# MLP up-projection: reordered Winograd products, staged operand building from held PSUM banks, and deferred stores with a later pool close before the down-projection

A Trainium2 kernel in Tile, reviewed for correctness before it was run.

## The reference

~~~python
import math
import jax, jax.numpy as jnp
from jax import lax
import numpy as np
D_MODEL = 1024
BATCH = 1
SEQ = 1024
DEPTH = 1
CHUNK = 64
MIX_WIDTH = D_MODEL
POOL_WIDTH = D_MODEL // 2
POOL_GROUPS = 4
POOL_GROUP_DIM = POOL_WIDTH // POOL_GROUPS
POOL_WINDOWS = (2, 4, 8, 16)
GDN_WIDTH = MIX_WIDTH - POOL_WIDTH
GDN_HEADS = 4
GDN_HEAD_DIM = GDN_WIDTH // GDN_HEADS
CONV_WIDTH = 4
D_FF = 4 * D_MODEL
EPS = 1e-6
IN_WIDTH = POOL_WIDTH + 4 * GDN_WIDTH + 2 * GDN_HEADS
kernel_name = "hybrid_pool_gdn_trunk"
def rms_norm(x, w):
    xf = x.astype(jnp.float32)
    y = xf * lax.rsqrt(jnp.mean(xf * xf, axis=-1, keepdims=True) + EPS)
    return (y * w.astype(jnp.float32)).astype(x.dtype)
def l2_norm(t):
    return t * lax.rsqrt(jnp.sum(t * t, axis=-1, keepdims=True) + EPS)
def pool_mixer(u, w_pool, pool_scale):
    B, S, _ = u.shape
    uf = u.astype(jnp.float32)
    cs = jnp.cumsum(uf, axis=1)
    count = jnp.arange(1, S + 1, dtype=jnp.float32)[None, :, None]
    outs = []
    for g, w in enumerate(POOL_WINDOWS):
        sl = slice(g * POOL_GROUP_DIM, (g + 1) * POOL_GROUP_DIM)
        c = cs[..., sl]
        prev = jnp.pad(c, ((0, 0), (w, 0), (0, 0)))[:, :S]
        mean = (c - prev) / jnp.minimum(count, float(w))
        outs.append(mean - uf[..., sl])
    pooled = jnp.stack(outs, axis=2).astype(u.dtype)
    mixed = jnp.einsum('bsgc,gcd->bsgd', pooled, w_pool)
    return mixed.reshape(B, S, POOL_WIDTH) * pool_scale
def causal_conv_silu(x, w):
    C = x.shape[-1]
    y = lax.conv_general_dilated(x, w[:, None, :].astype(x.dtype), window_strides=(1,),
                                 padding=[(CONV_WIDTH - 1, 0)],
                                 dimension_numbers=('NWC', 'WIO', 'NWC'),
                                 feature_group_count=C)
    return jax.nn.silu(y)
def gated_delta_net(q, k, v, z, a, b, a_log, dt_bias, gdn_norm):
    B, S, _ = q.shape
    H, Dh, C = GDN_HEADS, GDN_HEAD_DIM, CHUNK
    N = S // C
    f32 = jnp.float32
    def heads(t):
        return t.astype(f32).reshape(B, N, C, H, Dh).transpose(0, 3, 1, 2, 4)
    def per_head(t):
        return t.reshape(B, N, C, H).transpose(0, 3, 1, 2)
    qh = l2_norm(heads(q)) * (Dh ** -0.5)
    kh = l2_norm(heads(k))
    vh = heads(v)
    beta = per_head(jax.nn.sigmoid(b.astype(f32)))
    g = -jnp.exp(a_log.astype(f32)) * jax.nn.softplus(a.astype(f32) + dt_bias.astype(f32))
    gcum = jnp.cumsum(per_head(g), axis=-1)
    idx = jnp.arange(C)
    incl = idx[:, None] >= idx[None, :]
    strict = idx[:, None] > idx[None, :]
    diff = gcum[..., :, None] - gcum[..., None, :]
    decay_incl = jnp.exp(jnp.where(incl, diff, -jnp.inf))
    decay_strict = jnp.where(strict, decay_incl, 0.0)
    kb = kh * beta[..., None]
    m = jnp.einsum('bhncd,bhnjd->bhncj', kb, kh) * decay_strict
    lhs = jnp.eye(C, dtype=f32) + m
    rhs = jnp.concatenate([vh * beta[..., None], kb * jnp.exp(gcum)[..., None]], axis=-1)
    sol = lax.linalg.triangular_solve(lhs, rhs, left_side=True, lower=True)
    value, k_cumdecay = sol[..., :Dh], sol[..., Dh:]
    attn_inner = jnp.einsum('bhncd,bhnjd->bhncj', qh, kh) * decay_incl
    q_dec = qh * jnp.exp(gcum)[..., None]
    g_last = gcum[..., -1]
    k_dec = kh * jnp.exp(g_last[..., None] - gcum)[..., None]
    def step(state, inp):
        qd, kc, val, ai, kd, gl = inp
        v_new = val - jnp.einsum('bhcd,bhde->bhce', kc, state)
        o = jnp.einsum('bhcd,bhde->bhce', qd, state) + jnp.einsum('bhcj,bhje->bhce', ai, v_new)
        state = state * jnp.exp(gl)[..., None, None] + jnp.einsum('bhcd,bhce->bhde', kd, v_new)
        return state, o
    xs = (jnp.moveaxis(q_dec, 2, 0), jnp.moveaxis(k_cumdecay, 2, 0), jnp.moveaxis(value, 2, 0),
          jnp.moveaxis(attn_inner, 2, 0), jnp.moveaxis(k_dec, 2, 0), jnp.moveaxis(g_last, 2, 0))
    state0 = jnp.zeros((B, H, Dh, Dh), f32)
    _, o = lax.scan(step, state0, xs)
    o = o.transpose(1, 0, 3, 2, 4).reshape(B, S, H, Dh)
    o = o * lax.rsqrt(jnp.mean(o * o, axis=-1, keepdims=True) + EPS) * gdn_norm.astype(f32)
    o = o * jax.nn.silu(z.astype(f32).reshape(B, S, H, Dh))
    return o.reshape(B, S, GDN_WIDTH).astype(q.dtype)
def setup_inputs(seed: int = 0) -> dict:
    key = jax.random.key(seed)
    ks = jax.random.split(key, 16)
    nrm = jax.random.normal
    H, Dh = GDN_HEADS, GDN_HEAD_DIM
    x = nrm(ks[0], (BATCH, SEQ, D_MODEL), jnp.float32)
    norm_mix = 1.0 + 0.02 * nrm(ks[1], (DEPTH, D_MODEL), jnp.float32)
    w_in = nrm(ks[2], (DEPTH, D_MODEL, IN_WIDTH), jnp.float32) * D_MODEL ** -0.5
    conv_w = nrm(ks[3], (DEPTH, CONV_WIDTH, 3 * GDN_WIDTH), jnp.float32) * CONV_WIDTH ** -0.5
    w_pool = nrm(ks[4], (DEPTH, POOL_GROUPS, POOL_GROUP_DIM, POOL_GROUP_DIM), jnp.float32) * POOL_GROUP_DIM ** -0.5
    pool_scale = 1.0 + 0.1 * nrm(ks[5], (DEPTH, POOL_WIDTH), jnp.float32)
    a_log = jnp.log(jax.random.uniform(ks[6], (DEPTH, H), jnp.float32, 1.0, 16.0))
    dt = jnp.exp(jax.random.uniform(ks[7], (DEPTH, H), jnp.float32, math.log(1e-3), math.log(1e-1)))
    dt_bias = dt + jnp.log(-jnp.expm1(-dt))
    gdn_norm = 1.0 + 0.02 * nrm(ks[8], (DEPTH, Dh), jnp.float32)
    w_out = nrm(ks[9], (DEPTH, MIX_WIDTH, D_MODEL), jnp.float32) * MIX_WIDTH ** -0.5
    norm_mlp = 1.0 + 0.02 * nrm(ks[10], (DEPTH, D_MODEL), jnp.float32)
    w_up = nrm(ks[11], (DEPTH, D_MODEL, D_FF), jnp.float32) * D_MODEL ** -0.5
    w_down = nrm(ks[12], (DEPTH, D_FF, D_MODEL), jnp.float32) * D_FF ** -0.5
    norm_final = 1.0 + 0.02 * nrm(ks[13], (D_MODEL,), jnp.float32)
    return {"x": x, "norm_mix": norm_mix, "w_in": w_in, "conv_w": conv_w, "w_pool": w_pool,
            "pool_scale": pool_scale, "a_log": a_log, "dt_bias": dt_bias, "gdn_norm": gdn_norm,
            "w_out": w_out, "norm_mlp": norm_mlp, "w_up": w_up, "w_down": w_down,
            "norm_final": norm_final}
def reference(x, norm_mix, w_in, conv_w, w_pool, pool_scale, a_log, dt_bias, gdn_norm,
              w_out, norm_mlp, w_up, w_down, norm_final):
    P, G, H = POOL_WIDTH, GDN_WIDTH, GDN_HEADS
    h = x
    for l in range(DEPTH):
        u = rms_norm(h, norm_mix[l])
        proj = u @ w_in[l]
        pool_out = pool_mixer(proj[..., :P], w_pool[l], pool_scale[l])
        qkv = causal_conv_silu(proj[..., P:P + 3 * G], conv_w[l])
        z = proj[..., P + 3 * G:P + 4 * G]
        a = proj[..., P + 4 * G:P + 4 * G + H]
        b = proj[..., P + 4 * G + H:P + 4 * G + 2 * H]
        gdn_out = gated_delta_net(qkv[..., :G], qkv[..., G:2 * G], qkv[..., 2 * G:], z, a, b,
                                  a_log[l], dt_bias[l], gdn_norm[l])
        mix = jnp.concatenate([pool_out, gdn_out], axis=-1)
        h = h + mix @ w_out[l]
        u = rms_norm(h, norm_mlp[l])
        h = h + jnp.square(jax.nn.relu(u @ w_up[l])) @ w_down[l]
    return rms_norm(h, norm_final)
_drawn_inputs = setup_inputs
def setup_inputs(seed=0):
    import zlib
    import numpy as np
    out = dict(_drawn_inputs(seed))
    spreads = {}
    factors = {'norm_mix': 3.284,
     'gdn_norm': 20.044,
     'norm_mlp': 11.431,
     'norm_final': 20.313,
     'pool_scale': 2.874}
    for name, (base, spread) in spreads.items():
        noise = np.random.default_rng([zlib.crc32(name.encode()), seed]).standard_normal(out[name].shape)
        drawn = base * np.exp(spread * noise) if base else spread * noise
        out[name] = __import__('jax').numpy.asarray(drawn.astype(out[name].dtype))
    for name, factor in factors.items():
        out[name] = (out[name] * factor).astype(out[name].dtype)
    return out
~~~

## The kernel before

This version passed the check below.

Parts that the change does not touch are left out, as marked.

~~~python
from contextlib import ExitStack
import concourse.bass as bass
import concourse.tile as tile
from concourse import mybir
from concourse._compat import with_exitstack
F32 = mybir.dt.float32
F32R = mybir.dt.float32r
F16 = mybir.dt.float16
AF = mybir.ActivationFunctionType
ALU = mybir.AluOpType
PSUM = bass.MemoryType.PSUM
P = 128
D = 1024
S = 1024
FF = 4096
KT = D // P
NT = S // P
NH = 4
HALF = 512
CH = HALF // P
EPS = 1e-6
@with_exitstack
def hybrid_trunk(ctx, tc, x, norm_mix, w_in, conv_w, w_pool, pool_scale, a_log, dt_bias,
                 gdn_norm, w_out, norm_mlp, w_up, w_down, norm_final, out):
    nc = tc.nc
    V, A, G, T = nc.vector, nc.scalar, nc.gpsimd, nc.tensor
# ... lines 27 to 42 left out
    def opened(**kw):
        c = tc.tile_pool(**kw)
        return c, c.__enter__()
    def close(c):
        c.__exit__(None, None, None)
    const = ctx.enter_context(tc.tile_pool(name="const", bufs=1))
    ws = ctx.enter_context(tc.tile_pool(name="ws", bufs=2))
    big = ctx.enter_context(tc.tile_pool(name="big", bufs=9))
    psa = ctx.enter_context(tc.tile_pool(name="psa", bufs=2, space=PSUM))
    def acc_bank():
        return psa.tile([P, HALF], F32, name="acc", tag="acc")
    def big_tile(nm, shape, dt=F32):
        return big.tile([P] + shape, dt, name=nm, tag="big")
# ... lines 56 to 64 left out
    ident = const.tile([P, P], F32, name="ident")
    G.memset(ident, 1.0)
    G.affine_select(ident, ident, pattern=[[-1, P]], compare_op=ALU.is_equal, fill=0.0, base=0, channel_multiplier=1)
    mhalf = const.tile([P, 4], F32, name="mhalf")
# ... lines 69 to 73 left out
    def turned(nm, *srcs):
        n = sum(src.shape[0] for src in srcs)
        rows = cvp.tile([n, P], F32, name=f"r{nm}", tag="cy")
# ... lines 77 to 80 left out
        return rows, const.tile([P, n], F32, name=nm)
# ... lines 82 to 86 left out
    def work_bank():
        return psg.tile([P, HALF], F32, name="bank", tag="bank")
# ... lines 89 to 92 left out
    def split_w(src, shape, eng, hp=None, ht="wh", lt="wl", bufs=5, rp=None, rbufs=3):
        raw = (rp or ws).tile(shape, F32, name="raw", tag="raw", bufs=rbufs)
        last["load"] = nc.sync.dma_start(out=raw, in_=src)
        hp = hp or ws
        hi = hp.tile(shape, F32R, name=ht, tag=ht, bufs=bufs)
        lo = hp.tile(shape, F32R, name=lt, tag=lt, bufs=bufs)
        A.copy(hi, raw)
        eng.tensor_tensor(lo, raw, hi.bitcast(F32), op=ALU.subtract)
        return hi, lo
    def mm3(acc, wh, wl, mh, ml, first, last, goes_on=False):
        T.matmul(acc, wh, mh, first, False, goes_on)
        T.matmul(acc, wh, ml, False, False, goes_on)
        T.matmul(acc, wl, mh, False, last, goes_on)
    def mm3_steps(acc, wh, wl, mh, ml, first, last):
        T.matmul(acc, wh, mh, start=first, stop=False)
        yield
# ... lines 109 to 112 left out
    def rsqrt(s):
        n = s.shape[-1]
        last["rsqrt"] = G.tensor_tensor(s, s, mhalf[:, :n], op=ALU.pow)
    def rms_rstd(src, junk, st):
        A.activation(junk, src, AF.Square, accum_out=st)
        V.tensor_scalar(st, st, 1.0 / D, EPS, op0=ALU.mult, op1=ALU.add)
        rsqrt(st)
    def rms_tokens(src, xn):
        st = ws.tile([P, 1], F32, name="st", tag="st", bufs=4)
        rms_rstd(src, xn, st)
        V.tensor_scalar(xn, src, st, None, op0=ALU.mult)
    def turn(xs, k, pt, js=range(4)):
        for j in js:
            T.transpose(pt[:, j * P:(j + 1) * P], xs[j][:, k * P:(k + 1) * P], ident)
    def weigh(pt, k, hi, lo, nw):
        A.activation(hi, pt, AF.Copy, scale=nw[:, k:k + 1])
        last["lo"] = V.scalar_tensor_tensor(lo, pt, nw[:, k:k + 1], hi, op0=ALU.mult, op1=ALU.subtract)
    def u_part(i, q):
        return [upp.tile([P, 4, HALF], F32R, name=f"u{m}{i}", tag=f"u{m}", bufs=2) for m in "hl"]
# ... lines 132 to 151 left out
    wv = w_in2.rearrange("(k p) c -> p k c", p=P)
    def in_weights(col, eng):
        return [split_w(wv[:, 2 * b:2 * b + 2, col:col + 256], [P, 2, 256], eng) for b in range(4)]
    first_weights = in_weights(512 + 512, G)
# ... lines 156 to 161 left out
    pscale, gnorm, nmlp = cols[:, 48:52], const.tile([P, 1], F32, name="gnorm"), cols[:, 53:61]
    alog_b = const.tile([P, NH], F32, name="alog_b")
    dtb_b = const.tile([P, NH], F32, name="dtb_b")
    nc.sync.dma_start(out=alog_b, in_=a_log.broadcast_to([P, NH]))
    nc.sync.dma_start(out=dtb_b, in_=dt_bias.broadcast_to([P, NH]))
    wab_r = gp.tile([P, KT, 8], F32, name="wab_r")
    nc.sync.dma_start(out=wab_r, in_=w_in2[:, 2560:2568].rearrange("(k p) c -> p k c", p=P))
    wab = gp.tile([P, KT, 16], F32R, name="wab")
# ... lines 170 to 173 left out
    low_t = cvp.tile([P, P], F32, name="low_t", tag="cy")
    G.memset(low_t, 1.0)
    G.affine_select(low_t, low_t, pattern=[[-1, P]], compare_op=ALU.is_gt, fill=0.0, base=0, channel_multiplier=1)
    u_r = gp.tile([P, P], F32R, name="u_r")
    V.tensor_copy(u_r, low_t)
    ones_f = cvp.tile([P, P], F32, name="ones_f", tag="cy")
    G.memset(ones_f, 1.0)
    ones_r = gp.tile([P, P], F32R, name="ones_r")
    V.tensor_copy(ones_r, ones_f)
    ones_c = gp.tile([P, 1], F32, name="ones_c")
    G.memset(ones_c, 1.0)
    ident_h = gp.tile([P, P], F16, name="ident_h")
    V.tensor_copy(ident_h, ident)
    upto = gp.tile([P, P], F32, name="upto")
    V.tensor_tensor(upto, ones_f, low_t, op=ALU.subtract)
    upto_r = gp.tile([P, P], F32R, name="upto_r")
    V.tensor_copy(upto_r, upto)
    lev = []
    for l in range(7):
        b = 1 << l
        m = gp.tile([P, P], F16, name=f"lev{l}")
# ... lines 195 to 203 left out
    cnt_i = gp.tile([P, 16], mybir.dt.int32, name="cnt_i")
    G.iota(cnt_i, pattern=[[1, 16]], base=1, channel_multiplier=0)
    rcnt = gp.tile([P, 16], F32, name="rcnt")
    V.tensor_copy(rcnt, cnt_i)
    V.reciprocal(rcnt, rcnt)
    chalo = gp.tile([P, 12, 3], F32, name="chalo")
    phalo = gp.tile([P, NH, 16], F32, name="phalo")
# ... lines 211 to 243 left out
    def gates(i, hi, lo, res):
        def small(nm, dt=F32, keep=False):
            return gp.tile(sm, dt, name=f"{nm}{i}" if keep else nm, tag=f"{nm}{i}" if keep else nm)
# ... lines 247 to 250 left out
        abT = cvp.tile([16, HALF], F32, name="abT", tag="cy")
# ... lines 252 to 256 left out
        ab2 = gp.tile([P, CH, 16], F32, name="ab2", tag="ab2")
        A.copy(ab2, pa[:, :CH * 16].rearrange("p (c e) -> p c e", e=16))
        ab = gp.tile([P, CH, 8], F32, name="ab", tag="ab")
# ... lines 260 to 278 left out
        V.tensor_tensor(g_lo, ga, g_hi, op=ALU.subtract)
        A.activation(ge, ab[:, :, 4:8], AF.Exp, scale=-1.0)
        V.tensor_scalar(ge, ge, 1.0, None, op0=ALU.add)
        V.reciprocal(beta, ge)
        yield 6.0
        pg = work_bank()
        n = CH * NH
        for o, w in ((0, u_r), (n, ones_r), (2 * n, upto_r)):
            for first, g in ((True, g_hi), (False, g_lo)):
                T.matmul(pg[:, o:o + n], w, g.rearrange("p c h -> p (c h)"), start=first, stop=not first)
        A.activation(kds, pg[:, 0:n].rearrange("p (c h) -> p c h", h=NH), AF.Exp)
        V.tensor_tensor(kds, kds, beta, op=ALU.mult)
# ... lines 291 to 295 left out
    def conv_silu(i, acc, t, dst):
        cr = cvp.tile([P, 3 + HALF], F32, name="cr", tag="cr")
        if i == 0:
            V.memset(cr[:, 0:3], 0.0)
        else:
            V.tensor_copy(cr[:, 0:3], chalo[:, t, :])
        A.copy(cr[:, 3:], acc)
        if i == 0:
            V.tensor_copy(chalo[:, t, :], cr[:, HALF:HALF + 3])
        cy = cvp.tile([P, HALF], F32, name="cy", tag="cy")
        tap = [cols[:, e * 12 + t:e * 12 + t + 1] for e in range(4)]
        A.activation(cy, acc, AF.Copy, scale=tap[3])
        for e in range(3):
            V.scalar_tensor_tensor(cy, cr[:, e:e + HALF], tap[e], cy, op0=ALU.mult, op1=ALU.add)
        A.activation(dst, cy, AF.Tanh, scale=0.5)
        V.scalar_tensor_tensor(dst, dst, 1.0, cy, op0=ALU.add, op1=ALU.mult)
    def pool_group(i, acc, g, dst):
        w = 2 << g
        W = 16 + HALF
        pr = cvp.tile([P, W], F32, name="pr", tag="cr")
        if i == 0:
            V.memset(pr[:, 0:16], 0.0)
        else:
            V.tensor_copy(pr[:, 0:16], phalo[:, g, :])
        A.copy(pr[:, 16:], acc)
        if i == 0:
            V.tensor_copy(phalo[:, g, :], pr[:, HALF:HALF + 16])
        cur, n = pr, 1
        while n < w:
            nxt = cvp.tile([P, W], F32, name="nxt", tag="cy")
# ... lines 326 to 329 left out
        if i == 0:
            hd = gp.tile([P, 16], F32, name="hd", tag="gr")
            V.tensor_scalar(hd, rcnt, 1.0 / w, None, op0=ALU.max)
            V.tensor_tensor(hd, hd, cur[:, 16:32], op=ALU.mult)
            V.tensor_tensor(pr[:, 16:32], hd, pr[:, 16:32], op=ALU.subtract)
            o = 32
        V.scalar_tensor_tensor(pr[:, o:], cur[:, o:], 1.0 / w, pr[:, o:], op0=ALU.mult, op1=ALU.subtract)
        wr = cvp.tile([P, P], F32, name="wr", tag="wr", bufs=1)
        nc.sync.dma_start(out=wr, in_=w_pool[0, g])
        wgh = cvp.tile([P, P], F32R, name="wgh", tag="wgh", bufs=1)
        wgl = cvp.tile([P, P], F32R, name="wgl", tag="wgl", bufs=1)
        V.tensor_copy(wgh, wr)
        V.tensor_tensor(wgl, wr, wgh, op=ALU.subtract)
        ph = cvp.tile([P, HALF], F32R, name="ph", tag="ph", bufs=1)
        pl = cvp.tile([P, HALF], F32R, name="pl", tag="pl", bufs=1)
        A.copy(ph, pr[:, 16:])
        V.tensor_tensor(pl, pr[:, 16:], ph, op=ALU.subtract)
        yield 8.0 + g
        pp = work_bank()
        mm3(pp, wgh, wgl, ph, pl, True, True)
        A.activation(dst, pp, AF.Copy, scale=pscale[:, g:g + 1])
        done(f"p{i}{g}", 1.5)
    qT, kT, vT, zT, pT = {}, {}, {}, {}, {}
    COL = {"q": (512, qT), "k": (1024, kT), "v": (1536, vT), "z": (2048, zT), "p": (0, pT)}
    def project(i, what, eng, between=None):
        c0, dst = COL[what]
        hi, lo = u[i]
        dst[i] = big_tile(f"{what}T", [NH, HALF])
        for j in range(2):
            if j and between:
                yield from between()
            col = c0 + 256 * j
            wt = first_weights if i == 0 and what == "k" and j == 0 else in_weights(col, eng)
            acc = [acc_bank(), acc_bank()]
            for q in range(2):
                if i == 1 and what == "k" and j == 0:
                    yield f"u1{q}"
                for t in range(2):
                    for k in range(4 * q, 4 * q + 4):
                        wh, wl = (m[:, k % 2, t * P:(t + 1) * P] for m in wt[k // 2])
                        yield from mm3_steps(acc[t], wh, wl, hi[k], lo[k], k == 0, k == KT - 1)
                    if q == 0:
                        continue
                    h = 2 * j + t
                    d = dst[i][:, h, :]
                    if what == "p":
                        start(pool_group(i, acc[t], h, d))
                    elif what == "z":
                        A.activation(d, acc[t], AF.Tanh, scale=0.5)
                        V.scalar_tensor_tensor(d, d, 1.0, acc[t], op0=ALU.add, op1=ALU.mult)
                    else:
                        conv_silu(i, acc[t], "qkv".index(what) * 4 + h, d)
                if i == 0 and what == "p" and j == 1:
                    done(f"u0{q}")
        done(f"{what}{i}", 6.0)
    SLACK = 2.0
    KHOP = 8.0
    gts = {}
    hs = [P, NH, P]
    def bc(m):
        return m.unsqueeze(1).broadcast_to(hs)
    def bcol(m):
        return m.unsqueeze(2).broadcast_to(hs)
    def flat(m):
        return m.rearrange("p h c -> p (h c)")
    def gt(nm, bufs=1, dt=F32, shape=hs, tag=None):
        return gp.tile(shape, dt, name=nm, tag=tag or nm, bufs=bufs)
    def bank():
        return work_bank().rearrange("p (h c) -> p h c", h=NH)
    def mm(acc, lhsT, rhs, start=True, stop=True):
        for h in range(NH):
            T.matmul(acc[:, h, :], lhsT[:, h, :], rhs[:, h, :], start=start, stop=stop)
    def tr(acc, src):
        for h in range(NH):
            T.transpose(acc[:, h, :], src[:, h, :], ident)
    def squares(src, acc):
        junk = gt("junk", dt=F16, shape=[P, P])
        for h in range(NH):
            A.activation(junk, src[:, h, :], AF.Square, accum_out=acc[:, h:h + 1])
    def of_half(m, c):
        return m[c // CH][:, :, (c % CH) * P:(c % CH + 1) * P]
    def prepare(c, r):
        g_hi, g_lo, beta, kds, egl, eg, neg = (m[:, c % CH, :] for m in gts[c // CH])
        rh, rl = gt("rh", dt=F32R), gt("rl", dt=F32R)
        for dst, gg in ((rh, g_hi), (rl, g_lo)):
            for h in range(NH):
                A.activation(dst[:, h, :], upto, AF.Copy, scale=gg[:, h:h + 1].bitcast(F32))
        yield 2.0 * SLACK
        pd, pk = bank(), bank()
# ... lines 419 to 424 left out
        ds = gt("ds", tag="rh")
        G.tensor_tensor(ds, dec, bc(ident), op=ALU.subtract)
        rk = gt("rk", 2, shape=[P, NH])
        squares(pk, rk)
# ... lines 429 to 435 left out
        knT = gt("knT", 2)
        A.copy(knT, pn)
        kd = gt("kd", 2)
        G.tensor_tensor(kd, kn, bcol(kds), op=ALU.mult)
# ... lines 440 to 446 left out
        V.tensor_copy(m1, m)
        G.tensor_tensor(m2, m, m1, op=ALU.subtract)
        V.tensor_tensor(m1, m1, bc(ident_h), op=ALU.add)
        r.update(m1=m1, m2=m2, kd=kd, egl=egl, beta=beta, knT=knT, dec=dec, eg=eg, neg=neg)
        done(f"prepared{c}", 2.5 * SLACK)
    def query(c, r):
# ... lines 453 to 455 left out
        yield 1.0 * SLACK
        pa, ps = bank(), work_bank()
        mm(pa, r["knT"], qc)
        for h in range(NH):
# ... lines 460 to 468 left out
    def invert(c, r):
# ... lines 470 to 474 left out
        yield 1.0 * SLACK
        pt = bank()
        for h in range(NH):
            T.matmul(pt[:, h, :], tt[:, h, :], ident_h, start=True, stop=True)
        A.copy(t, pt)
        yield 0.9 * SLACK
        for l in range(1, 7):
# ... lines 482 to 487 left out
            yield 1.0 * SLACK
            pt, ptt = bank(), bank()
            mm(pt, tt, xx)
            mm(ptt, xx, tt)
            t, tt = gt("t", 3, F16), gt("tt", 3, F16)
            A.copy(t, pt)
            A.copy(tt, ptt)
            if l < 6:
                yield 1.0 * SLACK
        r.update(t=t, tt=tt)
        done(f"inverted{c}", 1.0 * SLACK)
    def correct(c, r):
# ... lines 500 to 504 left out
        ee = gt("ee", dt=F16)
        V.tensor_tensor(ee, bc(ident), pe, op=ALU.subtract)
        yield 1.0 * SLACK
        p1 = bank()
        mm(p1, ee, tt)
        hh = gt("hh", dt=F16)
        V.tensor_tensor(hh, p1, tt, op=ALU.add)
        yield 1.0 * SLACK
        yield f"scan{c - 1}" if c else "v0"
        if c == CH:
            yield "v1"
# ... lines 516 to 520 left out
        v = gt("v")
        A.activation(v, pv, AF.Copy, scale=0.5)
        r.update(v=v, ti=ti)
        done(f"corrected{c}", 1.0 * SLACK)
    state = [None]
    def scan(c, r):
        old = state[0]
        w = r["v"]
        if old is not None:
            pw = bank()
            mm(pw, r["knT"], old)
# ... lines 532 to 538 left out
        y = gt("y")
        A.copy(y, py)
        yield 1.0 * SLACK
        if c < NT - 1:
# ... lines 543 to 545 left out
            if old is None:
                V.tensor_copy(new, pst)
            else:
                for h in range(NH):
                    V.scalar_tensor_tensor(new[:, h, :], old[:, h, :], r["egl"][:, h:h + 1], pst[:, h, :], op0=ALU.mult,
# ... lines 551 to 553 left out
        mm(po, r["at"], y)
        if old is not None:
            pq, on = bank(), gt("on", tag="w")
            mm(pq, of_half(qT, c), old)
            A.copy(on, po)
            for h in range(NH):
                V.scalar_tensor_tensor(on[:, h, :], pq[:, h, :], r["eg"][:, h:h + 1], on[:, h, :], op0=ALU.mult,
# ... lines 561 to 565 left out
        rsqrt(so)
        on = po if old is not None else gt("on", tag="w")
        V.tensor_tensor(on, po, bcol(so), op=ALU.mult)
        done(f"scan{c}", 1.0)
        yield 4.0 * SLACK
        pt = bank()
        tr(pt, on)
        A.activation(of_half(qT, c), pt, AF.Copy, scale=gnorm)
        done(f"o{c}", 1.5)
    made = [{} for _ in range(NT)]
# ... lines 576 to 604 left out
    def second_u(xs):
        for q in range(2):
            yield f"u0{q}"
            th, tl = u_part(1, q)
            for k in range(4):
                pt = work_bank()
                turn(xs, 4 * q + k, pt)
                weigh(pt, 4 * q + k, th[:, k, :], tl[:, k, :], nmix)
                u[1][0].append(th[:, k, :])
                u[1][1].append(tl[:, k, :])
                yield 0.5
            done(f"u1{q}", 1.0)
    wov = w_out2.rearrange("(k p) n -> p k n", p=P)
    ht, pools = [], {}
    def load_h(i):
        for j in range(2):
            t = big_tile("h", [2, D])
            for e in range(2):
                r0 = (CH * i + 2 * j + e) * P
                nc.sync.dma_start(out=t[:, e, :], in_=x2[r0:r0 + P, :])
            ht.extend([t[:, 0, :], t[:, 1, :]])
    def wout_weights(n, ks):
        return [split_w(wov[:, k, n * HALF:(n + 1) * HALF], [P, HALF], V,
                        *((pools["wo"], "woh", "wol", 4) if k >= 4 else ())) for k in ks]
    def gate_out(t):
        i, cs = t // CH, (t % CH) * P
        o = qT[i][:, :, cs:cs + P]
        G.tensor_tensor(o, o, zT[i][:, :, cs:cs + P], op=ALU.mult)
    def out_split(t):
        i, cs = t // CH, (t % CH) * P
        mh = pools["mo"].tile([P, KT, P], F32R, name="mh", tag="mh")
        ml = pools["mo"].tile([P, KT, P], F32R, name="ml", tag="ml")
        for o, src in ((0, pT), (4, qT)):
            A.copy(mh[:, o:o + 4, :], src[i][:, :, cs:cs + P])
            V.tensor_tensor(ml[:, o:o + 4, :], src[i][:, :, cs:cs + P], mh[:, o:o + 4, :], op=ALU.subtract)
        return mh, ml
    def out_proj(t, n, wt, bank, parts=None):
        mh, ml = parts or out_split(t)
        acc = bank()
        for k in range(KT):
            wh, wl = wt[k]
            yield from mm3_steps(acc, mh[:, k, :], ml[:, k, :], wh, wl, k == 0, k == KT - 1)
        hsl = ht[t][:, n * HALF:(n + 1) * HALF]
        V.tensor_tensor(hsl, acc, hsl, op=ALU.add)
# ... lines 649 to 659 left out
    def conv_done():
        for g in range(NH):
            yield f"p1{g}"
        close(cvc)
        pools["moc"], pools["mo"] = opened(name="mo", bufs=2, side="right")
        start(gated(range(CH)))
    def dense():
# ... lines 667 to 685 left out
        wt[0] = wout_weights(0, range(4))
        close(upc)
        pools["woc"], pools["wo"] = opened(name="wo", bufs=2)
        wt[0] += wout_weights(0, range(4, KT))
        load_h(0)
        for n in range(2):
            if n:
                wt[1] = wout_weights(1, range(KT))
            for t in range(CH):
                if not n:
                    yield f"g{t}"
                yield from out_proj(t, n, wt[n], acc_bank, parts)
                parts = None
        load_h(1)
        start(gated(range(CH, NT - 1)))
        for t in range(CH, NT - 1):
            yield f"g{t}"
            yield from out_proj(t, 1, wt[1], acc_bank)
    def norm_v(i, j):
        xn = big_tile("xn2", [2, D])
        for e in range(2):
            rms_tokens(ht[CH * i + 2 * j + e], xn[:, e, :])
        return [xn[:, 0, :], xn[:, 1, :]]
    run(dense())
    xs = norm_v(0, 0) + norm_v(0, 1)
    finish()
    gate_out(NT - 1)
    close(pools["moc"])
    close(gpc)
    pools["moc"], pools["mo"] = opened(name="mo2", bufs=2)
    parts = out_split(NT - 1)
    TH, TL = {}, {}
    u2c, u2p = opened(name="u2", bufs=1, side="right", reuse_waits="tile")
    ub = [P, 4, HALF]
    for i in (1, 2):
        TH[i], TL[i] = (u2p.tile(ub, F32R, name=f"t{m}{i}") for m in "hl")
    R = {21: u2p.tile(ub, F32, name="r21", tag="r21"), 11: big_tile("r11", [4, HALF])}
    w2c, w2p = opened(name="w2", bufs=4, side="right", reuse_waits="tile")
    def whole(g):
        for _ in g:
            pass
    def turn_first(xs):
        for k in range(KT):
            pt = acc_bank() if k < 2 else work_bank()
            turn(xs, k, pt)
            i, j = (1, k) if k < 4 else (2, k - 4)
            weigh(pt, k, TH[i][:, j, :], TL[i][:, j, :], nmlp)
            A.activation(R[11 if k < 4 else 21][:, j, :], pt, AF.Copy, scale=nmlp[:, k:k + 1])
    turn_first(xs)
    whole(out_proj(NT - 1, 1, wt[1], acc_bank, parts))
    wt[0] = [split_w(wov[:, k, :HALF], [P, HALF], V, *((w2p, "w2h", "w2l", 4, w2p, 6) if k >= 4 else (None, "wh", "wl", 5)))
             for k in range(KT)]
    whole(out_proj(4, 0, wt[0], work_bank))
    whole(out_proj(5, 0, wt[0], work_bank))
    ys = norm_v(1, 0)
    whole(out_proj(6, 0, wt[0], work_bank))
    whole(out_proj(7, 0, wt[0], work_bank))
    ys += norm_v(1, 1)
    close(pools["moc"])
    close(pools["woc"])
    close(w2c)
    u3c, u3p = opened(name="u3", bufs=1, side="right", reuse_waits="tile")
    u3 = lambda nm, dt: u3p.tile(ub, dt, name=nm, tag="u3", bufs=6)
    R[12], R[2] = (u3(f"r{n}", F32) for n in (12, 2))
    cpc, cp = opened(name="cp", bufs=9, reuse_waits="tile")
    hdp = ctx.enter_context(tc.tile_pool(name="hd", bufs=1, space=bass.MemoryType.DRAM))
    NPAIR = FF // 256
    NS = NPAIR // 2
    hd = [{i: hdp.tile([P, 2, HALF], F32, name=f"hd{s}_{i}") for i in range(1, 8)} for s in range(NS)]
    wuv = w_up2.rearrange("(k p) f -> p k f", p=P)
    def c_tile(nm):
        return cp.tile([P, HALF], F32, name=nm, tag="c")
    def turn_second(ys):
        R[22] = [c_tile("r22") for _ in range(4)]
        def block(r, j):
            return R[22][j] if r == 22 else R[r][:, j, :]
        for k in range(KT):
            pt = acc_bank() if k < 2 else work_bank()
            turn(ys, k, pt)
            j = k % 4
            A.activation(block(12 if k < 4 else 22, j), pt, AF.Copy, scale=nmlp[:, k:k + 1])
            if k < 4:
                V.tensor_tensor(R[11][:, j, :], R[12][:, j, :], R[11][:, j, :], op=ALU.subtract)
            else:
                V.tensor_tensor(R[2][:, j, :], R[22][j], R[11][:, j, :], op=ALU.subtract)
                G.tensor_tensor(R[12][:, j, :], R[22][j], R[12][:, j, :], op=ALU.subtract)
                G.tensor_tensor(R[21][:, j, :], R[21][:, j, :], R[2][:, j, :], op=ALU.subtract)
        for i, r in ((6, 2), (7, 12), (5, 11), (4, 21), (3, 22)):
            TH[i] = (big_tile(f"th{i}", [4, HALF], F32R) if i in (5, 4) else
                     u2p.tile(ub, F32R, name="th3", tag="r21") if i == 3 else u3(f"th{i}", F32R))
            TL[i] = big_tile("tl3", [4, HALF], F32R) if i == 3 else u3(f"tl{i}", F32R)
            for j in range(4):
                A.copy(TH[i][:, j, :], block(r, j))
                V.tensor_tensor(TL[i][:, j, :], block(r, j), TH[i][:, j, :].bitcast(F32), op=ALU.subtract)
    def split(src, shape, hp, ht, lt, bufs):
        hi = hp.tile(shape, F32R, name=ht, tag=ht, bufs=bufs)
        lo = hp.tile(shape, F32R, name=lt, tag=lt, bufs=bufs)
        A.copy(hi, src)
        V.tensor_tensor(lo, src, hi.bitcast(F32), op=ALU.subtract)
        return hi, lo
    raws, tmp, made2 = {}, {}, set()
    def up_load(p):
        raws[p] = big_tile("wu", [KT, 256])
        nc.sync.dma_start(out=raws[p], in_=wuv[:, :, p * 256:(p + 1) * 256])
    def up_ready(p, i):
        r = raws[p]
        a11, a12, a21, a22 = r[:, :4, :P], r[:, 4:, :P], r[:, :4, P:], r[:, 4:, P:]
        if i == 1:
            G.tensor_tensor(a21, a21, a22, op=ALU.add)
        if i == 6:
            G.tensor_tensor(a11, a21, a11, op=ALU.subtract)
        src = {1: a11, 2: a12, 3: a12, 4: a22, 5: a21, 6: a11, 7: a11}[i]
        if i == 7:
            G.tensor_tensor(a11, a22, a11, op=ALU.subtract)
        out = split(src, [P, 4, P], ws, "wh", "wl", 5)
        made2.add((p, i))
        if i in (2, 6) and {(p, 2), (p, 6)} <= made2:
            G.tensor_tensor(a12, a12, a11, op=ALU.subtract)
        return out
    def keep(p, i, t):
        nc.sync.dma_start(out=hd[p // 2][i][:, p % 2, :], in_=t)
    def hidden(src, dst):
        A.activation(dst, src, AF.Relu)
        A.activation(dst, dst, AF.Square)
    def combine(p):
        m = tmp.pop(p)
        h11, h21, h22, h12 = m["h11"], m["p1"], m["u3"], m["u2"]
        s1, s2, s4 = c_tile("s1"), c_tile("s2"), c_tile("s4")
        V.tensor_tensor(s1, h12, h22, op=ALU.add)
        keep(p, 5, s1)
        V.tensor_tensor(s2, s1, h11, op=ALU.subtract)
        keep(p, 6, s2)
        V.tensor_tensor(h12, h11, h12, op=ALU.subtract)
        keep(p, 7, h12)
        V.tensor_tensor(s4, h21, s2, op=ALU.subtract)
        keep(p, 3, s4)
    def up_product(p, i, w):
        m = tmp.setdefault(p, {})
        if i in (1, 6, 5):
            m[{1: "a", 6: "b", 5: "c"}[i]] = work_bank()
        acc = m[{1: "a", 2: "a", 6: "b", 7: "b", 4: "b", 5: "c", 3: "c"}[i]]
        for j in range(4):
            mm3(acc, w[0][:, j, :], w[1][:, j, :], TH[i][:, j, :], TL[i][:, j, :], i in (1, 6, 5) and j == 0, j == 3,
                i not in (1, 6, 5))
        if i == 1:
            m["p1"] = c_tile("p1")
            A.copy(m["p1"], acc)
        elif i == 2:
            m["h11"] = c_tile("h11")
            hidden(acc, m["h11"])
            keep(p, 1, m["h11"])
        elif i == 6:
            m["u2"] = ws.tile([P, HALF], F32, name="u2", tag="raw", bufs=3)
            V.tensor_tensor(m["u2"], acc, m["p1"], op=ALU.add)
        elif i == 7:
            m["u3"] = c_tile("u3") if p == 1 else ws.tile([P, HALF], F32, name="u3", tag="raw", bufs=3)
            V.tensor_tensor(m["u3"], acc, m["p1"], op=ALU.add)
        elif i == 5:
            V.tensor_tensor(m["u3"], acc, m["u3"], op=ALU.add)
            hidden(m["u3"], m["u3"])
            keep(p, 4, m["u3"])
        elif i == 4:
            V.tensor_tensor(m["p1"], acc, m["p1"], op=ALU.add)
            hidden(m["p1"], m["p1"])
            keep(p, 2, m["p1"])
        else:
            V.tensor_tensor(m["u2"], acc, m["u2"], op=ALU.add)
            hidden(m["u2"], m["u2"])
            combine(p)
    order = [(0, 1), (1, 1), (0, 2), (1, 2), "turn"]
    order += [(0, 6), (1, 6), (0, 7), (1, 7), (0, 5), (1, 5), (0, 4), (1, 4), (0, 3), (1, 3)]
    for p in range(2, NPAIR):
        order += [(p, i) for i in (1, 6, 2, 7, 5, 4, 3)]
    LEAD = 2
    first = {}
    for n, e in enumerate(order):
        if e != "turn" and e[0] not in first:
            first[e[0]] = n
    ready = {}
    todo = [e for e in order if e != "turn"]
    loaded = done_n = 0
    def get_ready(upto):
        nonlocal done_n, loaded
        while done_n < min(upto, len(todo)):
            p, i = todo[done_n]
            while loaded <= min(p + 1, NPAIR - 1):
                up_load(loaded)
                loaded += 1
            ready[(p, i)] = up_ready(p, i)
            done_n += 1
    used = 0
    for e in order:
        if e == "turn":
            turn_second(ys)
            continue
        get_ready(used + 1 + LEAD)
        up_product(*e, ready.pop(e))
        used += 1
    close(cpc)
    close(u3c)
    close(u2c)
    wrc, wr = opened(name="wr", bufs=4, side="right", reuse_waits="tile")
    xrc, xr = opened(name="xr", bufs=4, side="right", reuse_waits="tile")
    nfc, nf = opened(name="nf", bufs=1, side="right", reuse_waits="tile")
    spc, sp = opened(name="sp", bufs=3, side="right", reuse_waits="tile")
    w2c, w2 = opened(name="wr2", bufs=4, reuse_waits="tile")
    pair2 = [P, 2, HALF]
    nfin = nf.tile([P, D], F32, name="nfin")
    wdv = w_down2.rearrange("(s q e p) n -> s e p q n", s=NS, q=2, e=2)
    LOADS = {1: (11,), 2: (21,), 6: (22,), 5: (12, 11), 7: (22, 12), 3: (22,), 4: (21,)}
    kept, raw_x, raw_w = [], {}, {}
    def down_load(i, s):
        w = raw_w[(i, s)] = []
        for n, blk in enumerate(LOADS[i]):
            t = (wr if n == 0 else w2).tile(pair2, F32, name="w", tag="w")
            e, c = blk // 10 - 1, blk % 10 - 1
            nc.sync.dma_start(out=t, in_=wdv[s][e][:, :, c * HALF:(c + 1) * HALF])
            w.append(t)
        x = raw_x[(i, s)] = xr.tile(pair2, F32, name="x", tag="x")
        nc.sync.dma_start(out=x, in_=hd[s][i])
    def down_ready(i, s):
        x, w = raw_x.pop((i, s)), raw_w.pop((i, s))
        t = w[0]
        if i == 5:
            if s % 2 == 0:
                kept.append(big_tile("kept", [4, HALF]))
            t = kept[s // 2][:, 2 * (s % 2):2 * (s % 2) + 2, :]
            V.tensor_tensor(t, w[0], w[1], op=ALU.subtract)
        elif i == 6:
            t = kept[s // 2][:, 2 * (s % 2):2 * (s % 2) + 2, :]
            V.tensor_tensor(t, w[0], t, op=ALU.subtract)
        elif i == 7:
            V.tensor_tensor(t, w[0], w[1], op=ALU.subtract)
        elif i == 4:
            V.tensor_tensor(t, w[0], kept[s // 2][:, 2 * (s % 2):2 * (s % 2) + 2, :], op=ALU.subtract)
        if (i, s) == (1, 0):
            parts = [[split(o[:, q, :], [P, HALF], ws, "wh", "wl", 5) for o in (x, t)] for q in range(2)]
            return [(*parts[q][0], *parts[q][1]) for q in range(2)]
        (sh, sl), (th, tl) = (split(o, pair2, sp, f"{m}h", f"{m}l", 3) for o, m in ((x, "s"), (t, "t")))
        return [(sh[:, q, :], sl[:, q, :], th[:, q, :], tl[:, q, :]) for q in range(2)]
    TARGET = {1: (0, 0), 6: (0, 1), 7: (1, 1), 4: (1, 0), 2: (0, 0), 5: (1, 1), 3: (0, 1)}
    chains = {}
    def down_sums(i, t, sets, first, last):
        acc = chains[("a" if i in (1, 6, 7, 4) else "b", t)]
        ts = slice(t * P, (t + 1) * P)
        units = [u for ops in sets for u in ops]
        for n, (sh, sl, th, tl) in enumerate(units):
            mm3(acc, sh[:, ts], sl[:, ts], th, tl, first and i in (1, 2, 5) and n == 0, last and n == len(units) - 1,
                i not in (1, 2, 5))
        if last:
            m, n = TARGET[i]
            hsl = ht[CH * m + t][:, n * HALF:(n + 1) * HALF]
            V.tensor_tensor(hsl, acc, hsl, op=ALU.add)
            if i in (3, 7, 4):
                final(CH * m + t, [0, 1] if i == 3 else [1] if i == 7 else [0], i != 7)
    stats = {}
    def final(t, ns, last):
        if t not in stats:
            stats[t] = nf.tile([P, 2], F32, name="stf", tag="stf", bufs=8)
        st = stats[t]
        for n in ns:
            sl = slice(n * HALF, (n + 1) * HALF)
            junk = nf.tile([P, HALF], F32, name="junk", tag="junk", bufs=2)
            A.activation(junk, ht[t][:, sl], AF.Square, scale=1.0 / 32, accum_out=st[:, n:n + 1])
            V.tensor_tensor(ht[t][:, sl], ht[t][:, sl], nfin[:, sl], op=ALU.mult)
        if last:
            V.scalar_tensor_tensor(st[:, 0:1], st[:, 0:1], EPS, st[:, 1:2], op0=ALU.add, op1=ALU.add)
            rsqrt(st[:, 0:1])
            V.tensor_scalar(ht[t][:, :HALF], ht[t][:, :HALF], st[:, 0:1], None, op0=ALU.mult)
            nc.sync.dma_start(out=out2[t * P:(t + 1) * P, :HALF], in_=ht[t][:, :HALF])
            A.activation(ht[t][:, HALF:], ht[t][:, HALF:], AF.Copy, scale=st[:, 0:1])
            nc.sync.dma_start(out=out2[t * P:(t + 1) * P, HALF:], in_=ht[t][:, HALF:])
    todo = [(i, s) for i in (1, 2, 5, 6, 7, 3, 4) for s in range(NS)]
    ready, n_loaded, n_made = {}, 0, 0
    for n, (i, s) in enumerate(todo):
        while n_loaded < min(n + 4, len(todo)):
            down_load(*todo[n_loaded])
            n_loaded += 1
        if n == 8:
            nc.sync.dma_start(out=nfin, in_=norm_final.rearrange("(o n) -> o n", o=1).broadcast_to([P, D]))
        while n_made < min(n + 3, len(todo)):
            ready[todo[n_made]] = down_ready(*todo[n_made])
            n_made += 1
        if s == 0 and i in (1, 2, 5):
            for t in range(4):
                chains[("a" if i == 1 else "b", t)] = acc_bank() if i != 1 and t < 2 else work_bank()
        if (i, s) == (4, NS - 2):
            continue
        sets = [ready.pop((i, s))]
        if (i, s) == (4, NS - 1):
            sets.insert(0, ready.pop((i, s - 1)))
        for t in range(4):
            down_sums(i, t, sets, s == 0, s == NS - 1)
    close(w2c)
    close(spc)
    close(nfc)
    close(xrc)
    close(wrc)
    close(psgc)
_INS = ['x', 'norm_mix', 'w_in', 'conv_w', 'w_pool', 'pool_scale', 'a_log', 'dt_bias', 'gdn_norm',
        'w_out', 'norm_mlp', 'w_up', 'w_down', 'norm_final']
_OUTS = [((1, 1024, 1024), 'float32')]
def kernel(**inputs):
    import numpy as _np
    import concourse.bacc as _bacc
    import concourse.tile as _tile
    from concourse import mybir as _mybir
    from concourse.bass_utils import run_bass_kernel_spmd as _run
    nc = _bacc.Bacc("TRN2", target_bir_lowering=False, num_devices=1)
    arrays, args = {}, []
    for name in _INS:
        a = _np.ascontiguousarray(inputs[name])
        arrays[f"in_{name}_dram"] = a
        args.append(nc.dram_tensor(f"in_{name}_dram", a.shape, _mybir.dt.from_np(a.dtype), kind="ExternalInput").ap())
    for i, (shape, dtype) in enumerate(_OUTS):
        dt = _mybir.dt.from_np(_np.dtype(dtype))
        args.append(nc.dram_tensor(f"out_{i}_dram", shape, dt, kind="ExternalOutput").ap())
# ... lines 1003 to 1005 left out
    got = tuple(r.results[0][f"out_{i}_dram"] for i in range(len(_OUTS)))
    return got[0]
~~~

## The change

The change aims to shorten stalls around the second token half of the up-projection. From pair 2 on, the seven-product scheme runs as 1, 6, 2, 5, 7, 3, 4. The right-hand operands are built in stages (`turn_second`, `operands_5`, `operands_7`, `operands_4`), partly straight from the transposed PSUM banks instead of from an SBUF copy. The first two pairs take their first weight split from pool `cp` and their sums on the Vector engine. The last pair's stores are queued behind the first down-projection loads, and `cp` stays open until its space is needed.

~~~diff
--- before.py
+++ after.py
@@ -746,38 +746,53 @@
     close(w2c)
     u3c, u3p = opened(name="u3", bufs=1, side="right", reuse_waits="tile")
     u3 = lambda nm, dt: u3p.tile(ub, dt, name=nm, tag="u3", bufs=6)
     R[12], R[2] = (u3(f"r{n}", F32) for n in (12, 2))
+    TH[3], TL[3], TH[6], TL[6] = (u3(nm, F32R) for nm in ("th3", "tl3", "th6", "tl6"))
     cpc, cp = opened(name="cp", bufs=9, reuse_waits="tile")
     hdp = ctx.enter_context(tc.tile_pool(name="hd", bufs=1, space=bass.MemoryType.DRAM))
     NPAIR = FF // 256
     NS = NPAIR // 2
     hd = [{i: hdp.tile([P, 2, HALF], F32, name=f"hd{s}_{i}") for i in range(1, 8)} for s in range(NS)]
     wuv = w_up2.rearrange("(k p) f -> p k f", p=P)
     def c_tile(nm):
         return cp.tile([P, HALF], F32, name=nm, tag="c")
+    turned_banks = {}
+    def weighed(r, k, x):
+        V.scalar_tensor_tensor(r, turned_banks[k], nmlp[:, k:k + 1], x, op0=ALU.mult, op1=ALU.subtract)
+    def parts_of(i, src):
+        for j in range(4):
+            A.copy(TH[i][:, j, :], src[j])
+            V.tensor_tensor(TL[i][:, j, :], src[j], TH[i][:, j, :].bitcast(F32), op=ALU.subtract)
+    def rows_of(r):
+        return [R[r][:, j, :] for j in range(4)]
     def turn_second(ys):
-        R[22] = [c_tile("r22") for _ in range(4)]
-        def block(r, j):
-            return R[22][j] if r == 22 else R[r][:, j, :]
         for k in range(KT):
-            pt = acc_bank() if k < 2 else work_bank()
+            pt = turned_banks[k] = acc_bank() if k in (0, 1, 6, 7) else work_bank()
             turn(ys, k, pt)
             j = k % 4
-            A.activation(block(12 if k < 4 else 22, j), pt, AF.Copy, scale=nmlp[:, k:k + 1])
             if k < 4:
-                V.tensor_tensor(R[11][:, j, :], R[12][:, j, :], R[11][:, j, :], op=ALU.subtract)
+                A.activation(R[12][:, j, :], pt, AF.Copy, scale=nmlp[:, k:k + 1])
+                weighed(R[11][:, j, :], k, R[11][:, j, :])
             else:
-                V.tensor_tensor(R[2][:, j, :], R[22][j], R[11][:, j, :], op=ALU.subtract)
-                G.tensor_tensor(R[12][:, j, :], R[22][j], R[12][:, j, :], op=ALU.subtract)
-                G.tensor_tensor(R[21][:, j, :], R[21][:, j, :], R[2][:, j, :], op=ALU.subtract)
-        for i, r in ((6, 2), (7, 12), (5, 11), (4, 21), (3, 22)):
-            TH[i] = (big_tile(f"th{i}", [4, HALF], F32R) if i in (5, 4) else
-                     u2p.tile(ub, F32R, name="th3", tag="r21") if i == 3 else u3(f"th{i}", F32R))
-            TL[i] = big_tile("tl3", [4, HALF], F32R) if i == 3 else u3(f"tl{i}", F32R)
-            for j in range(4):
-                A.copy(TH[i][:, j, :], block(r, j))
-                V.tensor_tensor(TL[i][:, j, :], block(r, j), TH[i][:, j, :].bitcast(F32), op=ALU.subtract)
+                weighed(R[2][:, j, :], k, R[11][:, j, :])
+        parts_of(6, rows_of(2))
+        for j in range(4):
+            weigh(turned_banks[4 + j], 4 + j, TH[3][:, j, :], TL[3][:, j, :], nmlp)
+    def operands_5():
+        TH[5], TL[5] = (big_tile(f"t{m}5", [4, HALF], F32R) for m in "hl")
+        parts_of(5, rows_of(11))
+    def operands_7():
+        for j in range(4):
+            weighed(R[12][:, j, :], 4 + j, R[12][:, j, :])
+        R[4] = [c_tile("r4") for _ in range(4)]
+        for j in range(4):
+            V.tensor_tensor(R[4][j], R[21][:, j, :], R[2][:, j, :], op=ALU.subtract)
+        TH[7], TL[7] = u3("th7", F32R), big_tile("tl7", [4, HALF], F32R)
+        parts_of(7, rows_of(12))
+    def operands_4():
+        TH[4], TL[4] = u2p.tile(ub, F32R, name="th4", tag="r21"), u3("tl4", F32R)
+        parts_of(4, R[4])
     def split(src, shape, hp, ht, lt, bufs):
         hi = hp.tile(shape, F32R, name=ht, tag=ht, bufs=bufs)
         lo = hp.tile(shape, F32R, name=lt, tag=lt, bufs=bufs)
         A.copy(hi, src)
@@ -789,28 +804,38 @@
         nc.sync.dma_start(out=raws[p], in_=wuv[:, :, p * 256:(p + 1) * 256])
     def up_ready(p, i):
         r = raws[p]
         a11, a12, a21, a22 = r[:, :4, :P], r[:, 4:, :P], r[:, :4, P:], r[:, 4:, P:]
+        eng = V if p < 2 else G
         if i == 1:
-            G.tensor_tensor(a21, a21, a22, op=ALU.add)
+            eng.tensor_tensor(a21, a21, a22, op=ALU.add)
         if i == 6:
-            G.tensor_tensor(a11, a21, a11, op=ALU.subtract)
+            eng.tensor_tensor(a11, a21, a11, op=ALU.subtract)
         src = {1: a11, 2: a12, 3: a12, 4: a22, 5: a21, 6: a11, 7: a11}[i]
         if i == 7:
-            G.tensor_tensor(a11, a22, a11, op=ALU.subtract)
-        out = split(src, [P, 4, P], ws, "wh", "wl", 5)
+            eng.tensor_tensor(a11, a22, a11, op=ALU.subtract)
+        if i == 1 and p < 2:
+            out = split(src, [P, 4, P], cp, "c", "c", 9)
+        else:
+            out = split(src, [P, 4, P], ws, "wh", "wl", 5)
         made2.add((p, i))
         if i in (2, 6) and {(p, 2), (p, 6)} <= made2:
-            G.tensor_tensor(a12, a12, a11, op=ALU.subtract)
+            eng.tensor_tensor(a12, a12, a11, op=ALU.subtract)
         return out
+    late = []
     def keep(p, i, t):
+        if p == NPAIR - 1 and i != 1:
+            late.append((p, i, t))
+        else:
+            store(p, i, t)
+    def store(p, i, t):
         nc.sync.dma_start(out=hd[p // 2][i][:, p % 2, :], in_=t)
     def hidden(src, dst):
         A.activation(dst, src, AF.Relu)
         A.activation(dst, dst, AF.Square)
     def combine(p):
         m = tmp.pop(p)
-        h11, h21, h22, h12 = m["h11"], m["p1"], m["u3"], m["u2"]
+        h11, h21, h22, h12 = m["h11"], m["p1"], m["v5"], m["u2"]
         s1, s2, s4 = c_tile("s1"), c_tile("s2"), c_tile("s4")
         V.tensor_tensor(s1, h12, h22, op=ALU.add)
         keep(p, 5, s1)
         V.tensor_tensor(s2, s1, h11, op=ALU.subtract)
@@ -836,69 +861,69 @@
             keep(p, 1, m["h11"])
         elif i == 6:
             m["u2"] = ws.tile([P, HALF], F32, name="u2", tag="raw", bufs=3)
             V.tensor_tensor(m["u2"], acc, m["p1"], op=ALU.add)
+        elif i == 5:
+            m["v5"] = c_tile("v5") if p == 1 else ws.tile([P, HALF], F32, name="v5", tag="raw", bufs=3)
+            V.tensor_tensor(m["v5"], acc, m["p1"], op=ALU.add)
         elif i == 7:
-            m["u3"] = c_tile("u3") if p == 1 else ws.tile([P, HALF], F32, name="u3", tag="raw", bufs=3)
-            V.tensor_tensor(m["u3"], acc, m["p1"], op=ALU.add)
-        elif i == 5:
-            V.tensor_tensor(m["u3"], acc, m["u3"], op=ALU.add)
-            hidden(m["u3"], m["u3"])
-            keep(p, 4, m["u3"])
-        elif i == 4:
+            V.tensor_tensor(m["v5"], acc, m["v5"], op=ALU.add)
+            hidden(m["v5"], m["v5"])
+            keep(p, 4, m["v5"])
+        elif i == 3:
+            V.tensor_tensor(m["u2"], acc, m["u2"], op=ALU.add)
+            hidden(m["u2"], m["u2"])
+        else:
             V.tensor_tensor(m["p1"], acc, m["p1"], op=ALU.add)
             hidden(m["p1"], m["p1"])
             keep(p, 2, m["p1"])
-        else:
-            V.tensor_tensor(m["u2"], acc, m["u2"], op=ALU.add)
-            hidden(m["u2"], m["u2"])
             combine(p)
-    order = [(0, 1), (1, 1), (0, 2), (1, 2), "turn"]
-    order += [(0, 6), (1, 6), (0, 7), (1, 7), (0, 5), (1, 5), (0, 4), (1, 4), (0, 3), (1, 3)]
+    order = [(0, 1), (1, 1), lambda: turn_second(ys), (0, 2), (1, 2), operands_5, (0, 6), (1, 6), operands_7,
+             (0, 5), (1, 5), (0, 3), (1, 3), operands_4, (0, 7), (1, 7), (0, 4), (1, 4)]
     for p in range(2, NPAIR):
-        order += [(p, i) for i in (1, 6, 2, 7, 5, 4, 3)]
+        order += [(p, i) for i in (1, 6, 2, 5, 7, 3, 4)]
     LEAD = 2
-    first = {}
-    for n, e in enumerate(order):
-        if e != "turn" and e[0] not in first:
-            first[e[0]] = n
     ready = {}
-    todo = [e for e in order if e != "turn"]
+    todo = [e for e in order if not callable(e)]
     loaded = done_n = 0
     def get_ready(upto):
         nonlocal done_n, loaded
         while done_n < min(upto, len(todo)):
             p, i = todo[done_n]
-            while loaded <= min(p + 1, NPAIR - 1):
+            while loaded <= min(max(p + (p > 1), 1), NPAIR - 1):
                 up_load(loaded)
                 loaded += 1
             ready[(p, i)] = up_ready(p, i)
+            if (p, i) == (0, 4):
+                up_load(loaded)
+                loaded += 1
             done_n += 1
     used = 0
     for e in order:
-        if e == "turn":
-            turn_second(ys)
+        if callable(e):
+            e()
             continue
         get_ready(used + 1 + LEAD)
         up_product(*e, ready.pop(e))
         used += 1
-    close(cpc)
     close(u3c)
     close(u2c)
     wrc, wr = opened(name="wr", bufs=4, side="right", reuse_waits="tile")
     xrc, xr = opened(name="xr", bufs=4, side="right", reuse_waits="tile")
     nfc, nf = opened(name="nf", bufs=1, side="right", reuse_waits="tile")
     spc, sp = opened(name="sp", bufs=3, side="right", reuse_waits="tile")
-    w2c, w2 = opened(name="wr2", bufs=4, reuse_waits="tile")
     pair2 = [P, 2, HALF]
     nfin = nf.tile([P, D], F32, name="nfin")
     wdv = w_down2.rearrange("(s q e p) n -> s e p q n", s=NS, q=2, e=2)
     LOADS = {1: (11,), 2: (21,), 6: (22,), 5: (12, 11), 7: (22, 12), 3: (22,), 4: (21,)}
     kept, raw_x, raw_w = [], {}, {}
     def down_load(i, s):
         w = raw_w[(i, s)] = []
         for n, blk in enumerate(LOADS[i]):
-            t = (wr if n == 0 else w2).tile(pair2, F32, name="w", tag="w")
+            if n and "w2" not in pools:
+                close(cpc)
+                pools["w2c"], pools["w2"] = opened(name="wr2", bufs=4, reuse_waits="tile")
+            t = (pools["w2"] if n else wr).tile(pair2, F32, name="w", tag="w")
             e, c = blk // 10 - 1, blk % 10 - 1
             nc.sync.dma_start(out=t, in_=wdv[s][e][:, :, c * HALF:(c + 1) * HALF])
             w.append(t)
         x = raw_x[(i, s)] = xr.tile(pair2, F32, name="x", tag="x")
@@ -960,8 +985,10 @@
     for n, (i, s) in enumerate(todo):
         while n_loaded < min(n + 4, len(todo)):
             down_load(*todo[n_loaded])
             n_loaded += 1
+        while late:
+            store(*late.pop(0))
         if n == 8:
             nc.sync.dma_start(out=nfin, in_=norm_final.rearrange("(o n) -> o n", o=1).broadcast_to([P, D]))
         while n_made < min(n + 3, len(todo)):
             ready[todo[n_made]] = down_ready(*todo[n_made])
@@ -975,9 +1002,9 @@
         if (i, s) == (4, NS - 1):
             sets.insert(0, ready.pop((i, s - 1)))
         for t in range(4):
             down_sums(i, t, sets, s == 0, s == NS - 1)
-    close(w2c)
+    close(pools["w2c"])
     close(spc)
     close(nfc)
     close(xrc)
     close(wrc)
~~~

## The check

The check is the build for the chip, then a run in the instruction-level simulator with its race detector on. The run must end, and the outputs must be finite and agree with the reference within bounds. The ways it can end:

A. it passes
B. a data race: two accesses to the same memory (SBUF, PSUM or DRAM) that nothing orders, a PSUM bank conflict among them
C. a semaphore race: a wait that different increments can meet, or an increment or clear that is not ordered with a wait and can change what the wait sees
D. deadlock or hang: instructions wait on each other for ever, whether the build finds the cycle, the simulator stops, or the run times out
E. NaN or inf turns up in an output or on the way
F. wrong values: finite, but they differ from the reference by more than the check allows
G. a read of memory that was never written or still holds another tile's data, or an access out of bounds
H. the build refuses the kernel: no space, an operand or instruction that the hardware rules do not allow, or a check of the builder such as low-precision accumulation
I. the chip stops the program with an error

## The review, before the run

**Algebra.** In the new order v5 = P5+P1, and at i=7 it gains the "b" bank (P6+P7), which gives h22. At i=3 u2 = P6+P1 gains "c" (P5+P3), which gives h12. At i=4 p1 gains "b" (P6+P7+P4), which gives h21. `combine` now reads `m["v5"]`. p1 is overwritten only at i=4, after its last use as an addend. Starts remain on 1, 6 and 5, each the first product of its bank.

**Weights.** a11 becomes S2 at i=6 and S3 at i=7. a12 is updated once both 2 and 6 are made, which is before 7 in both orders. The split for 2 precedes that update.

**Right operands.** `weighed` computes pt·nmlp − x, so R11, R2 and R12 keep their old values. R4 = R21 − R2 replaces the in-place update. Each `weighed` has one PSUM input. `weigh` fills TH3/TL3 as it already fills TH1 and TH2.

**u3, 6 slots.** First writes are R12, R2, TH6, TL6, TH3, TL3. TH7 is the seventh and needs a freed slot, but `parts_of(7, rows_of(12))` still reads R12. R2's last reader is the R4 subtraction, which comes before that call, so TH7 takes R2's slot. This relies on slots coming from a free pool, not strict rotation. Tag "big" already needs that, because `ht` pins four slots. TL4 then takes R12's slot. TH4 takes tag "r21" after R4 has read R21.

**big, 9 slots.** ht 4, R11, ys 2, raw0 and raw1 make 9. TH5/TL5 replace ys after the transposes, and TL7 replaces R11 after `parts_of(5, …)`. raw2 is requested only after `up_ready(0, 4)`, raw0's last reader. raw3 follows `up_ready(1, 4)`. From then on there are two rotating raws.

**cp, 9 slots.** Four split tiles, p1×2, h11×2 and r4[0] make 9. r4[1..3] and v5 of pair 1 reuse the four split tiles, which are free after products (0,1) and (1,1). The peak is exactly 9. s1, s2 and s4 follow the release of r4 in `operands_4`.

**ws "raw", 3 slots.** u2 of both pairs and v5 of pair 0 fill it, as before.

**PSUM.** The down phase already needs six work banks and two acc banks. a0, a1 and transposes 2–5 fill six. b0/b1 reuse banks 2 and 3. c0/c1 come after a0/a1 and after banks 4 and 5 are freed in `operands_7`. acc 6 and 7 wait for acc 0 and 1, whose readers are all in the same loop.

**Late stores.** `late` drains at n=0. The loads before it are (1,0) to (1,3), which touch `hd[0..3][1]`. `hd[7][1]` is never late, and `hd[7][2]` is loaded at n=12. `close(cpc)` happens at n=13 with load (5,0), after every late store. Nothing in pair 15's products waits for these stores, so they cannot close a cycle with the earlier loads on the SP queue.

**Pools and space.** `cp` is on top of the left side, and u3 and u2 close in order on the right. wr, xr, nf and sp need 16+16+8.25+48 = 88.25 KiB against 88 KiB for u2+u3, now with the 18 KiB of `cp` still open. With big 72, ws about 26.1 and const about 1 KiB, the total is about 205.4 KiB. The Trainium skill's SBUF page gives about 208 usable. That is roughly 256 bytes more than `cp` with u2+u3 took before, with over 2 KiB to spare, unless the omitted lines hold large constants.

**Numerics.** Only the order of fp32 sums changes, and every term remains a three-product split.

**Least trust.** TH7's slot in `operands_7`, together with the exact-fit count of "c" tiles. A cycle there would show as a build-time deadlock. The counts close, but without margin.

Chances: A 85%, B 2%, C 1%, D 5%, E 1%, F 2%, G 1%, H 3%, I 0%.

Forecast: A.

## The result

The version passed the check. It also gave the right result on a Trainium2 chip.

## An earlier try

An earlier version of this change deadlocked:

~~~text
DeadlockException: Deadlock detected!
Tile tl5_6017 (needed by I-6019, InstTensorTensor from kernel.py::765) is waiting for a slot of tag 'big' of pool 'big' (bufs=9); all of that tag's slots are held by h_4597, h_4600, h_5269, h_5272, r11_5485, th5_6016, wu_5850, wu_5852, wu_5859.
Tile wh_6145 (needed by I-6147, InstTensorCopy from kernel.py::798) is waiting for a slot of tag 'wh' (without tag= or offset=, a tile's tag is its name) of pool 'ws' (bufs=5); all of that tag's slots are held by wh_6026, wh_6045, wh_6086, wh_6105, wh_6125.
Tile tl4_6165 (needed by I-6167, InstTensorTensor from kernel.py::765) is waiting for a slot of tag 'u3' of pool 'u3' (bufs=6); all of that tag's slots are held by r12_5783, th3_5785, th6_5787, th7_6076, tl3_5786, tl6_5788.
If the tiles on a line above must be live at the same time, raise bufs= for their tag or give some of them another tag.
  line 1027, in kernel: with _tile.TileContext(nc, schedule_with_timeline_sim=True) as tc:
~~~

From that version to this one:

~~~diff
--- before.py
+++ after.py
@@ -883,22 +883,25 @@
         order += [(p, i) for i in (1, 6, 2, 5, 7, 3, 4)]
     LEAD = 2
     ready = {}
     todo = [e for e in order if not callable(e)]
     loaded = done_n = 0
     def get_ready(upto):
         nonlocal done_n, loaded
         while done_n < min(upto, len(todo)):
             p, i = todo[done_n]
-            while loaded <= min(p + 1, NPAIR - 1):
+            while loaded <= min(max(p + (p > 1), 1), NPAIR - 1):
                 up_load(loaded)
                 loaded += 1
             ready[(p, i)] = up_ready(p, i)
+            if (p, i) == (0, 4):
+                up_load(loaded)
+                loaded += 1
             done_n += 1
     used = 0
     for e in order:
         if callable(e):
             e()
             continue
         get_ready(used + 1 + LEAD)
         up_product(*e, ready.pop(e))
         used += 1
~~~

## Which parts matter

Each of these was run through the same check:

- the change without its part at lines 884 to 891 (from `close(cpc)`) of the kernel before: was refused by the build ("AssertionError: tile_pool() guard was already exited /   line 1033, in kernel: hybrid_trunk(tc, *args) /   line 989, in hybrid_trunk: down_load(*todo[n_loaded])")

## Why

**Tag "big", nine slots, is the place the earlier try decides.** With the old bound `min(p + 1, NPAIR - 1)`, the first call is `get_ready(3)`. It handles (0,1), (1,1) and (0,2), and at p = 1 the bound of 2 issues the load of pair 2. Calls up to `operands_5` reach only pairs 0 and 1, so exactly three `wu` tiles come before it in code.

`operands_5` then first-writes TH5, and after it TL5. The holders listed for `tl5_6017` are four `h`, `r11`, `th5` and three `wu`. All were first written before TL5, and all have readers at or after TL5's first write:

- R11 is read by that same subtract and by the rest of `parts_of(5, rows_of(11))`.
- TH5 is read by products that also need TL5.
- The `h` tiles are read in the down phase.
- The `wu` tiles are read by later `up_ready` calls. Those calls need "wh" slots, and the second line of the message shows the five "wh" slots held.

TL5 therefore waits on tiles whose release comes after TL5.

The new bound `max(p + (p > 1), 1)` stays at 1 for p = 0 and 1. Pair 2 is loaded only after `up_ready(0, 4)`, the last reader of pair 0's raw tile. At TL5 the holders are four `h`, R11, TH5 and two `wu`, which is eight, so TL5 takes the ninth slot. TL7 then takes R11's slot after `parts_of(5, …)`. Pair 3's load comes at (2,1), after `up_ready(1, 4)`. The slip was one load too early in code, and the extra load took a slot that `ys` had freed.

**Tag "u3", six slots.** The holders listed in the deadlock include `th7_6076` and no `r2`, so TH7 had already obtained a slot. `tl4_6165` waited because R12 is read by `parts_of(7, rows_of(12))`. That call also writes TL7, which comes after TL5 in tag "big". The "big" change releases this line too.

**Tag "c", nine slots.** Two `p1`, two `h11`, four `r4` and pair 1's `v5` make nine once the four split tiles are consumed by products (0,1) and (1,1). No "c" tile waited in the deadlock message, and the passing build fits. A tenth live tile was not run.

**PSUM.** `psa` has two banks. Transposes 6 and 7 reuse the acc banks of 0 and 1, whose readers sit in the same loop. For pairs 0 and 1 the "a" banks are last read at i = 2, before the 6-products; for later pairs product 6 comes before product 2. Starts remain on 1, 6 and 5. In `(1, 6, 2, 5, 7, 3, 4)` each bank is read before its next accumulation: 5 before 3, and 6, 7, 4 in that order. Exchanging 5 and 3 would make product 3 look up `m["c"]` before product 5 has created it; not run.

**Late stores.** Six stores of the last pair are drained at n = 0 by `while late:`. The earliest load of a late block is (2, 7), index 15, issued at n = 12. The pool closes at n = 13, with load (5, 0). Each store thus precedes both its reader and the close. Draining at n = 12 or later, at the same place in the loop, would put the load of `hd[7][2]` before its store; not run.

**Close of `cp`.** Keeping the old lines from `close(cpc)` makes `down_load` close the pool a second time, and the build refuses with "guard was already exited". That run shows that the two edits belong together. It does not show whether late stores from an early-closed pool would be safe, because that kernel never reached scheduling.

**Not settled.** The omitted lines hide the exact SBUF total; the build shows only that it fits. Speed is not shown.

## On a chip

The result on a Trainium2 chip was right in the run that was made. The check's race detector also looks for PSUM bank conflicts. They matter on the chip because the Trainium skill's PSUM page says the hardware does not arbitrate and colliding reads mostly get wrong data. No timing is printed, so whether the reordering saves time is open.

## The review in hindsight

The forecast was right. The deciding step was the count of tag "big": "ht 4, R11, ys 2, raw0 and raw1 make 9", followed by "raw2 is requested only after `up_ready(0, 4)`, raw0's last reader". The earlier try lacked exactly that condition, and its holder list is this count with TH5 and a third `wu` in place of the two `ys`.

The ranking of risk did not match the place where the earlier try failed. "Least trust" went to TH7's slot in `operands_7` and to the "c" count. In the deadlock message TH7 already holds a "u3" slot, and no "c" tile waits. The first line of that message is TL5 in "big", which fits exactly in the final version, as the other two tags do. At that point eight slots are held, and one earlier load closes the cycle, because R11 is read by the very subtract that first writes TL5. The review's clause "TH5/TL5 replace ys after the transposes" is right, but the review did not say that it depends on the odd bound in `get_ready`. Comparing `max(p + (p > 1), 1)` with the plain `p + 1`, and counting the slots for both, would have shown where the margin lies.

The late-store trace, with n = 0, 12 and 13, is correct.

## What to carry to other kernels

When operand building is moved between products, recount the slots of every shared tag at each first write in code order, prefetch loads included. A load issued one step early can take the slot that a later tile needs. Look closely at a tile whose first write reads the only tile that could free its slot, because it cannot wait for that tile. When a pool's close moves to a later place, remove the old close in the same edit, since a second close is refused at build.
